# A change to a kernel

A Trainium2 kernel in raw Bass. Each change is traced through the code before it is run; then its result is given, and at the end why.

## The inputs

From the reference program:

~~~python
D_MODEL = 2048
BATCH = 1
SEQ = 512
DEPTH = 1
DEC_BATCH = 8
DEC_SEQ = 1
PAST_LEN = 2048
PAGE_SIZE = 128
HEAD_DIM = 64
D_RWKV = D_MODEL // 2
D_ATT = D_MODEL - D_RWKV
D_MIX = D_RWKV + D_ATT
N_RWKV_HEADS = D_RWKV // HEAD_DIM
N_ATT_HEADS = D_ATT // HEAD_DIM
LORA_W = 96
LORA_A = 96
SHIFT_W = 3 * D_RWKV + LORA_W + LORA_A
D_IN = SHIFT_W + D_RWKV + 4 * D_ATT
DIL_PATTERNS = ((128, 1), (512, 4), (2048, 16))
WIN_MAX = max(w for w, _ in DIL_PATTERNS)
BLK = 128
RMS_EPS = 1e-6
GN_EPS = 64e-5
L2_EPS = 1e-12
kernel_name = 'rwkv7_dilated_swa_parallel_heads_step'
_drawn_inputs = setup_inputs
def setup_inputs(seed: int = 0) -> dict:
    key = jax.random.key(seed)
    ks = jax.random.split(key, 24)
    f32 = jnp.float32
    buf = min(WIN_MAX, PAST_LEN)
    nrm = lambda k, shape, s: s * jax.random.normal(k, shape, f32)
    return {
        'x_prompt': nrm(ks[0], (BATCH, SEQ, D_MODEL), 1.0),
        'x_sample': nrm(ks[1], (DEC_BATCH, DEC_SEQ, D_MODEL), 1.0),
        'state_wkv': nrm(ks[2], (DEC_BATCH, N_RWKV_HEADS, HEAD_DIM, HEAD_DIM), 0.3),
        'state_shift': nrm(ks[3], (DEC_BATCH, SHIFT_W), 1.0),
        'cache_k_win': nrm(ks[4], (DEC_BATCH, buf, N_ATT_HEADS, HEAD_DIM), 1.0),
        'cache_v_win': nrm(ks[5], (DEC_BATCH, buf, N_ATT_HEADS, HEAD_DIM), 1.0),
        'norm_w': 1.0 + nrm(ks[6], (D_MODEL,), 0.05),
        'w_in': nrm(ks[7], (D_MODEL, D_IN), D_MODEL ** -0.5),
        'mu_shift': jax.random.uniform(ks[8], (SHIFT_W,), f32, 0.0, 1.0),
        'w0': jax.random.uniform(ks[9], (D_RWKV,), f32, -2.5, 0.5),
        'w_up': nrm(ks[10], (LORA_W, D_RWKV), 0.5 * LORA_W ** -0.5),
        'a0': nrm(ks[11], (D_RWKV,), 0.5),
        'a_up': nrm(ks[12], (LORA_A, D_RWKV), 0.5 * LORA_A ** -0.5),
        'k_k': 0.85 + nrm(ks[13], (D_RWKV,), 0.05),
        'k_a': 1.0 + nrm(ks[14], (D_RWKV,), 0.05),
        'r_k': nrm(ks[15], (N_RWKV_HEADS, HEAD_DIM), 0.1),
        'gn_w': 1.0 + nrm(ks[16], (D_RWKV,), 0.05),
        'gn_b': nrm(ks[17], (D_RWKV,), 0.05),
        'q_norm': 1.0 + nrm(ks[18], (HEAD_DIM,), 0.05),
        'k_norm': 1.0 + nrm(ks[19], (HEAD_DIM,), 0.05),
        'w_out': nrm(ks[20], (D_MIX, D_MODEL), D_MIX ** -0.5),
    }
def setup_inputs(seed=0):
    import zlib
    import numpy as np
    out = dict(_drawn_inputs(seed))
    spreads = {}
    factors = {'k_k': 3.301, 'gn_w': 2.974, 'gn_b': 3.022, 'q_norm': 8.0}
    for name, (base, spread) in spreads.items():
        noise = np.random.default_rng([zlib.crc32(name.encode()), seed]).standard_normal(out[name].shape)
        drawn = base * np.exp(spread * noise) if base else spread * noise
        out[name] = __import__('jax').numpy.asarray(drawn.astype(out[name].dtype))
    for name, factor in factors.items():
        out[name] = (out[name] * factor).astype(out[name].dtype)
    return out
~~~

## The kernel

This version passes the check below. Parts that the changes do not touch are left out, as marked.

~~~python
from contextlib import ExitStack
import numpy as np
import concourse.bass as bass
from concourse import mybir
from concourse.alu_op_type import AluOpType as ALU
ACT = mybir.ActivationFunctionType
F32 = mybir.dt.float32
F32R = mybir.dt.float32r
D = 2048
T = 512
NB = 8
TT = T + NB
HT = TT // 2
HD = 64
DR = D // 2
NH = DR // HD
PAIRS = NH // 2
KT = D // 128
LORA = 96
# ... lines 20 to 23 left out
C = 128
NC = T // C
# ... lines 26 to 37 left out
NPV = len(PV)
ROW_NW = NPV * 8
ROW_MU = ROW_NW + KT
ROW_QK = ROW_MU + 2
ROWS = ROW_QK + 2
# ... lines 43 to 68 left out
    mult = multiplicity(dist)
# ... lines 70 to 79 left out
    at, n = {}, 0
    for k, v in table.items():
        at[k] = (n, n + v.shape[1])
# ... lines 83 to 86 left out
class Steps:
    def __init__(self, names, ahead=True):
        self.first = len(names) if ahead else 0
        self.names = names
        self.n = len(names)
        self.index = {k: j for j, k in enumerate(names)}
        assert len(self.index) == self.n
        self.turn = 0
    def at(self, i, name):
        return i * self.n + (self.first + self.index[name] + 1)
    def start(self, i):
        return i * self.n + self.first
    def one(self, name):
        assert self.names[self.turn % self.n] == name, (self.names[self.turn % self.n], name)
        self.turn += 1
        return 1
# ... lines 103 to 105 left out
    def take(self, *shape):
        n = int(np.prod(shape))
        a = self.base[:, self.pos:self.pos + n]
        self.pos += n
        assert self.pos <= self.size, (self.pos, self.size)
        if len(shape) == 2:
            a = a.rearrange("p (a b) -> p a b", a=shape[0])
        elif len(shape) == 3:
            a = a.rearrange("p (a b c) -> p a b c", a=shape[0], b=shape[1])
        return a
# ... lines 116 to 131 stand in the diff
    assert behind[names[-1]] >= 0, behind[names[-1]]
    out, at = {}, 0
    for k in names:
# ... lines 135 to 137 left out
def build(nc, x_prompt, x_sample, state_wkv, state_shift, cache_k, cache_v, norm_w, w_in, mu_shift,
# ... lines 139 to 142 left out
    xp = x_prompt[0].rearrange("(t p) d -> p t d", p=128)
    xs = x_sample[:, 0, :]
# ... lines 145 to 148 left out
    kp_view = k_p[0].rearrange("(t p) h d -> p t (h d)", p=128)
    vp_view = v_p[0].rearrange("(t p) h d -> p t (h d)", p=128)
    ks_view = k_s[:, 0].rearrange("b h d -> b (h d)")
    vs_view = v_s[:, 0].rearrange("b h d -> b (h d)")
    mix_d = nc.dram_tensor("mix_scratch", (D, TT), F32, kind="Internal").ap()
    with ExitStack() as ctx:
# ... lines 155 to 158 left out
        XH = sb("XH", [128, KT, TT], F32R)
        XL = sb("XL", [128, KT, TT], F32R)
# ... lines 161 to 164 left out
        PT = sb("PT", [128, ROWS])
        SST = sb("SST", [128, 26, NB])
        BIAS = sb("BIAS", [128, 3])
        ARENA_N = 26000
        AREN = sb("AREN", [128, ARENA_N])
        ACC = [ctx.enter_context(nc.psum_tensor(f"acc{j}", [128, 2, 512], F32)) for j in range(2)]
        HB = ctx.enter_context(nc.psum_tensor("head_banks", [128, 4, 512], F32))
        ca = {k: CA[:, a:b] for k, (a, b) in AT_A.items()}
        ident, blk, blkmean = ca["ident"], ca["blk"], ca["blkmean"]
# ... lines 174 to 176 left out
        s_xt = [sem(f"x_landed{t}") for t in range(5)]
# ... lines 178 to 180 left out
        s_half, s_evac = sem("half_multiplied"), sem("tile_evacuated")
        s_zero = sem("pair_buffers_zeroed")
        p_pe, p_act, p_dve, p_pool = sem("pro_pe"), sem("pro_act"), sem("pro_dve"), sem("pro_pool")
        a_pe, a_act, a_dve, a_pool = sem("a_pe"), sem("a_act"), sem("a_dve"), sem("a_pool")
        b_pe, b_act, b_dve, b_pool = sem("b_pe"), sem("b_act"), sem("b_dve"), sem("b_pool")
# ... lines 186 to 189 left out
        o_k, o_v, o_skv = sem("k_out"), sem("v_out"), sem("sample_kv_out")
# ... lines 191 to 196 left out
        o_y = [sem(f"y_out{j}") for j in range(2)]
        pro = Arena(AREN, ARENA_N)
        XTOK = pro.take(5, D)
# ... lines 200 to 206 stand in the diff
        LU = aa.take(2, 128)
        S0 = aa.take(8, HD)
        z_at, z_end = aa.pos, aa.pos + 4 * (TT + 1)
        Z = aa.take(4, TT + 1)
# ... lines 211 to 220 left out
        RHS, U, S = aa.take(2, 128), aa.take(NC, 128), aa.take(NC, 128)
# ... lines 222 to 224 left out
        RV = aa.take(6, HD)
# ... lines 226 to 241 left out
        lo = Arena(AREN, ARENA_N)
        lo.pos = pro.pos
# ... lines 244 to 250 left out
        ZB = Z[:, :, 1:TT + 1]
        assert ba.pos <= z_at
        ba.pos = z_end
        SQ, LN, RNB = ba.take(2, TT), ba.take(2, TT), ba.take(2, TT)
        QP = ba.take(2, TT)
        KN, GGB = ba.take(TT), ba.take(TT)
        KTOK, VTOK = ba.take(QB, 128), ba.take(QB, 128)
        SKV = ba.take(2, 128)
# ... lines 259 to 263 left out
        PRF = PR.rearrange("p b c -> p (b c)")
# ... lines 265 to 268 left out
        KC, VC = ba.take(3, NB, 128), ba.take(3, NB, 128)
        cc = Arena(AREN, ARENA_N)
        YT = cc.take(2, TT)
# ... lines 272 to 283 stand in the diff
                        if (l, s) != (last, "tr")],
                      *[f"{s}{c}" for c in range(NC) for s in ("rhs", "u", "s", "y")],
                      "st", "mean", "var"])
        ACT_A = Steps(["ksq", "sgw", "sga", "sgg", "ln", "rn", "e1", "e2", "g", "dcs", "tail", "vec",
                       "nn01", "nn23", "tokb", "tokk", "tokv", "rv",
                       *[f"{s}{l}" for l in LV for s in ("qt", "tr") if (l, s) != (last, "tr")],
                       *[f"{s}{c}" for c in range(NC) for s in ("rhs", "u")],
# ... lines 291 to 293 left out
        DVE_A = Steps(["gnp", "ssm", "scan", "lcm", "lc0", "gl0", "gl", "t1", "kp", "prod",
                       "kk", "at", "kka", "rt", "bt", "kt", "bon",
                       *half_grams(0, "a"), *half_grams(2, "b"),
                       *[f"{s}{l}" for l in LV for s in ("qt", "xa", "xb", "tr")
                         if (l, s) != (last, "tr")],
                       "s0", "vm", "v8", "p1", "sa", "sw", "s1", "p2", "sb", "p3", "s2", "sc", "p4", "ry", "ye", "s3",
# ... lines 300 to 313 stand in the diff
        DVE_C = Steps(["ya", "yb"], ahead=False)
        span_a, span_b = spread(BEHIND_A, PE_A.names), spread(BEHIND_B, PE_B.names)
        def group_a(i):
            return i * 2 + 1
        def group_b(i):
            return i * 2 + (1 + 2 * PAIRS)
        GROUP_C = 1 + 4 * PAIRS
# ... lines 321 to 325 left out
        def round_half(act, g, k, M=128):
            act.wait_ge(s_w[k % 4], (g + (k // 4 + 1)) * 16)
            if not (isinstance(g, int) and 4 * g + k < 2):
                act.wait_ge(s_half, g * 4 + (k - 1))
            act.activation(WH[:, k % 2, :, 0:M], WR[:, k % 4, :, 0:M], ACT.Copy).then_inc(s_hi, 1)
        def rest_half(pool, g, k, M=128):
# ... lines 332 to 335 left out
            pool.tensor_tensor(WL[:, k % 2, :, 0:M], WR[:, k % 4, :, 0:M],
                               WH[:, k % 2, :, 0:M].bitcast(F32), ALU.subtract).then_inc(s_lo, 1)
        def multiply_unit(pe, g, u, M=128):
            t, kt, k = u // KT, u % KT, u // 8
            if u % 8 == 0:
                pe.wait_ge(s_lo, g * 4 + (k + 1))
            if kt == 0 and not (isinstance(g, int) and 2 * g + t < 2):
                pe.wait_ge(s_evac, g * 2 + (t - 1))
            acc = ACC[t % 2]
            j = kt % 8
            for n, (w, x) in enumerate(((WH, XH), (WH, XL), (WL, XH))):
                for hf in range(2):
                    mm = pe.matmul(acc[0:M, hf, 0:HT], w[:, k % 2, j, 0:M], x[:, kt, hf * HT:(hf + 1) * HT],
                                   start=(kt == 0 and n == 0), stop=(kt == KT - 1 and n == 2))
            if u % 8 == 7:
                mm.then_inc(s_half, 1)
        def evacuate(act, g, t, dst, M=128):
            act.wait_ge(s_half, g * 4 + (2 * t + 2))
            act.activation(dst, ACC[t % 2][0:M, :, 0:HT], ACT.Copy).then_inc(s_evac, 1)
        def two(a):
            return a.rearrange("p (a b) -> p a b", a=2)
        def pe_fill(pe, span, g, name):
            for u in span[name]:
# ... lines 359 to 371 stand in the diff
            return i * n + (1 + count) * n
        block = ctx.enter_context(nc.Block())
        HBF = HB[:, :, :].rearrange("p a b -> p (a b)")
        par_view = PT[:, 0:8 * NPV].rearrange("p (v i) -> p i v", i=8)
        ssp_view = SST[:, 0:24, :].rearrange("p (s i) b -> p i s b", i=8)
        P_ = {k: PAR[:, j:j + 1] for j, k in enumerate(PV[:NPV - 2])}
        eps_rms, eps_gn, ln_back = BIAS[:, 0:1], BIAS[:, 1:2], BIAS[:, 2:3]
        def w_half(off, i, k):
            cols = w_view[:, :, off:off + DR].rearrange("p t (i c) -> p t i c", i=PAIRS)
# ... lines 381 to 393 stand in the diff
            for k in range(8):
                load_half(sp, group_a(0), k, w_half(OFF_A[k // 2], 0, k))
            def lora_up(i):
                if not isinstance(i, int) or i > 0:
                    sp.wait_ge(a_pe, PE_A.at(i - 1, "lora"))
                else:
                    sp.wait_ge(p_pe, PE_P.at(0, f"x{KT - 1}"))
                up = (w_up, a_up)
                for j in range(2):
                    sp.dma_start(LU[0:LORA, j, :], up[j].rearrange("l (i c) -> l i c", i=PAIRS)[:, i, :]).then_inc(s_lu, 16)
# ... lines 404 to 465 left out
            sp.wait_ge(s_half, 4 * GROUP_C)
            mt = mix_d.rearrange("(t p) c -> p t c", p=128)
            for q, (a, b, pairs) in enumerate(((0, KT // 2, 0), (KT // 2, KT - 1, PAIRS - 1), (KT - 1, KT, PAIRS))):
                sp.wait_ge(o_mix, done(0, PAIRS + pairs, 16))
                sp.dma_start(XL[:, a:b, :].bitcast(F32), mt[:, a:b, :]).then_inc(s_mt[q], 16)
            sp.wait_ge(b_pe, PE_B.start(PAIRS))
            sp.wait_ge(b_act, ACT_B.start(PAIRS))
# ... lines 473 to 475 left out
            with sp.Fori(1, D // 256) as m:
                for k in range(4):
                    load_half(sp, m + GROUP_C, k, wo_half(m, k))
                for t in range(2):
                    x_again(m, t)
        @block.gpsimd
# ... lines 482 to 491 stand in the diff
                rest_half(pool, group_a(0), k)
            def pair_a(i, g, ahead=True):
                def feed(name):
                    pool_feed(pool, span_a, g, name, ahead)
                pool.wait_ge(a_act, ACT_A.at(i, "sgg"))
                pool.tensor_tensor(GG, GG, Z[:, 3, 1:TT + 1], ALU.mult).then_inc(a_pool, POOL_A.one("gate"))
                for name in ("lora", "kk", "tail", "bonus", "vec", *GRAMS):
# ... lines 499 to 520 left out
                def feed(name):
                    if fill:
                        pool_feed(pool, span_b, g, name, ahead)
# ... lines 524 to 538 left out
            for k in range(KT):
                pool.wait_ge(c_act, ACT_CP.at(0, f"hi{k}"))
                pool.tensor_tensor(XL[:, k, :], XL[:, k, :].bitcast(F32), XH[:, k, :].bitcast(F32),
                                   ALU.subtract).then_inc(c_pool, 1)
# ... lines 543 to 548 left out
        def _(pe):
# ... lines 550 to 553 left out
            pe.transpose(HB[:, 0, 0:ROWS], ROWT[0:ROWS, :], ident[0:ROWS, 0:ROWS]).then_inc(p_pe, PE_P.one("rows"))
            pe.wait_ge(s_srow, 16)
            for j in range(24):
                pe.transpose(HB[:, 1, NB * j:NB * (j + 1)], SROW[0:NB, 128 * j:128 * (j + 1)], ident[0:NB, 0:NB])
            for j in range(2):
# ... lines 559 to 579 stand in the diff
                    pe.wait_ge(s_evac, 2)
                    for j in range(2):
                        tr = pe.transpose(HB[0:NB + 1, 0, LORA * j:LORA * (j + 1)], ZL[0:LORA, j, T:TT + 1],
                                          ident[0:LORA, 0:LORA])
                    tr.then_inc(p_pe, PE_P.one("ltail"))
                multiply_unit(pe, group_a(0), u)
            pe.wait_ge(p_act, ACT_P.n)
            def pair_a(i, g):
# ... lines 588 to 598 left out
                mm.then_inc(a_pe, PE_A.one("lora"))
# ... lines 600 to 603 left out
                mm.then_inc(a_pe, PE_A.one("kk"))
# ... lines 605 to 607 left out
                mm.then_inc(a_pe, PE_A.one("tail"))
# ... lines 609 to 629 left out
                for n, name in enumerate((*GRAMS, "tokb", "tokk", "tokv", "bcast")):
                    bank = (2 + n) % 4
# ... lines 632 to 654 left out
                for l in LV:
                    nm = NM[(l - 1) % 2]
                    for h in range(2):
                        hn = "ab"[h]
                        bank = (3, 0)[h]
# ... lines 660 to 682 left out
                    for h in range(2):
                        hn = "ab"[h]
                        bank = (1, 2)[h]
# ... lines 686 to 706 left out
                    for h in range(2) if l < last else ():
                        hn = "ab"[h]
                        bank = (3, 0)[h]
# ... lines 710 to 779 left out
            def pair_b(i, g, fills=True):
# ... lines 781 to 789 left out
                mm.then_inc(b_pe, PE_B.one("ssum"))
                fill("ssum")
                pe.wait_ge(b_act, ACT_B.at(i, "ln"))
# ... lines 793 to 795 left out
                mm.then_inc(b_pe, PE_B.one("tokk"))
                for t in range(QB):
                    mm = pe.transpose(HB[:, 1, 128 * t:128 * (t + 1)], ZB[:, 2, 128 * t:128 * (t + 1)], ident)
                mm.then_inc(b_pe, PE_B.one("tokv"))
                fill("tokv")
                pe.transpose(HB[0:NB, 2, 0:128], KN[:, T:TT], ident)
                pe.transpose(HB[0:NB, 2, 128:256], ZB[:, 2, T:TT], ident).then_inc(b_pe, PE_B.one("stok"))
                fill("stok")
                pe.wait_ge(b_dve, DVE_B.at(i, "qs"))
                pe.wait_ge(b_act, ACT_B.at(i, "tokv"))
                for b in range(NB):
                    mm = pe.matmul(HB[:, b // 4, 128 * (b % 4):128 * (b % 4 + 1)], QS[:, b:b + 1].to_broadcast([128, 128]),
                                   ident, start=True, stop=True)
                mm.then_inc(b_pe, PE_B.one("qb"))
                fill("qb")
                def score(j):
                    h, b = JS[j]
                    n = 128 * (b + 1)
                    if j < 2:
                        pe.wait_ge(b_dve, DVE_B.at(i, "pr2"))
                    else:
                        pe.wait_ge(b_dve, DVE_B.at(i, f"mx{j - 2}"))
                    pe.matmul(HB[:, j % 2, 0:n], QP[:, h, 128 * b:128 * (b + 1)], KN[:, 0:n], start=True, stop=True)\
# ... lines 819 to 827 stand in the diff
                        mm = pe.matmul(HB[:, 2, 128 * t:128 * (t + 1)], PP[:, j % 2, 128 * t:128 * (t + 1)],
                                       DG[:, j % 2, :], start=True, stop=True)
                    mm.then_inc(b_pe, PE_B.one(f"t{j}"))
                    fill(f"t{j}")
                    pe.wait_ge(b_act, ACT_B.at(i, f"tp{j}"))
# ... lines 833 to 839 left out
                pe.wait_ge(b_dve, DVE_B.at(i, f"dg{nj - 1}"))
# ... lines 841 to 844 left out
                mm.then_inc(b_pe, PE_B.one("sct"))
# ... lines 846 to 852 left out
                mm.then_inc(b_pe, PE_B.one("pwt"))
                fill("pwt")
                pe.wait_ge(b_act, ACT_B.at(i, "pwc"))
# ... lines 856 to 895 left out
        def _(act):
            act.sem_inc(a_act, ACT_A.n)
            act.sem_inc(b_act, ACT_B.n)
            act.wait_ge(p_dve, DVE_P.at(0, "zrow"))
# ... lines 900 to 905 left out
            act.dma_start(ROWT[ROW_MU:ROW_MU + 2, 0:LORA], mu_shift[3 * DR:SHIFT].rearrange("(i c) -> i c", c=LORA))\
               .then_inc(s_rows, 16)
            for j, v in enumerate((q_norm, k_norm)):
                for h in range(2):
                    act.dma_start(ROWT[ROW_QK + j:ROW_QK + j + 1, HD * h:HD * (h + 1)],
# ... lines 911 to 939 stand in the diff
            evacuate(act, 0, 0, two(ZL[0:LORA, 0, 1:TT + 1]), LORA)
            round_half(act, group_a(0), 0)
            round_half(act, group_a(0), 1)
            evacuate(act, 0, 1, two(ZL[0:LORA, 1, 1:TT + 1]), LORA)
            for k in range(1, 8):
                round_half(act, group_a(0), k + 1)
# ... lines 946 to 949 left out
                if k == 3:
                    act.wait_ge(p_dve, DVE_P.at(0, "lmix"))
                    act.activation(TW[0:LORA, :], ML[0:LORA, 0, :], ACT.Tanh)
                    act.activation(AD[0:LORA, :], ML[0:LORA, 1, :], ACT.Copy).then_inc(p_act, ACT_P.one("tanh"))
                if k == 6:
                    act.wait_ge(p_pe, PE_P.at(0, "ltail"))
                    act.activation(LTAIL[0:NB + 1, :, :], HB[0:NB + 1, 0, 0:2 * LORA].rearrange("p (a b) -> p a b", a=2),
                                   ACT.Copy).then_inc(p_act, ACT_P.one("ltail"))
                    act.wait_ge(p_act, ACT_P.at(0, "ltail"))
# ... lines 959 to 963 left out
            def pair_a(i, g, z_next):
                def feed(name):
# ... lines 966 to 972 stand in the diff
                act.activation(two(A_), HB[:, 2:4, 0:HT], ACT.Sigmoid, bias=P_["a0"]).then_inc(a_act, ACT_A.one("sga"))
                act.wait_ge(s_evac, group_a(i) * 2 + 4)
                act.wait_ge(a_dve, DVE_A.start(i))
                act.activation(GG, Z[:, 3, 1:TT + 1], ACT.Sigmoid).then_inc(a_act, ACT_A.one("sgg"))
                act.preload_act_table_set("natural_log_exp_and_others")
                feed("lora")
                feed("kk")
                act.wait_ge(a_dve, DVE_A.at(i, "ssm"))
                act.activation(SSM, SSM, ACT.Ln, scale=float(2 ** LNS)).then_inc(a_act, ACT_A.one("ln"))
                act.wait_ge(a_act, ACT_A.at(i, "ln"))
                act.activation(RN, SSM, ACT.Exp, scale=-0.5, bias=ln_back).then_inc(a_act, ACT_A.one("rn"))
                act.wait_ge(a_dve, DVE_A.at(i, "gl"))
                act.activation(E1, LC, ACT.Exp, scale=-DEC).then_inc(a_act, ACT_A.one("e1"))
                act.activation(E2, LC, ACT.Exp, scale=DEC).then_inc(a_act, ACT_A.one("e2"))
                act.activation(G, GL, ACT.Exp, scale=-DEC).then_inc(a_act, ACT_A.one("g"))
                act.activation(DCS, SGW[:, T:TT], ACT.Exp, scale=-DEC).then_inc(a_act, ACT_A.one("dcs"))
                act.wait_ge(a_pe, PE_A.at(i, "tail"))
                act.wait_ge(o_tail, done(0, i, 32))
                act.activation(TAIL[0:NB + 1, :, :].rearrange("p a b -> p (a b)"), HB[0:NB + 1, 2, 0:384], ACT.Copy)\
                   .then_inc(a_act, ACT_A.one("tail"))
                act.wait_ge(a_act, ACT_A.at(i, "tail"))
# ... lines 994 to 998 left out
                act.wait_ge(a_pe, PE_A.at(i, "vec"))
                act.activation(VEC[0:NB, :, :].rearrange("p a b -> p (a b)"), HBF[0:NB, 0:768], ACT.Copy)\
                   .then_inc(a_act, ACT_A.one("vec"))
# ... lines 1002 to 1061 left out
            def next_a(i):
                def dst(s):
                    if s == 0:
                        act.wait_ge(a_pool, POOL_A.at(i, "gate"))
                        act.wait_ge(a_pe, PE_A.at(i, "tail"))
# ... lines 1067 to 1071 left out
            def squares(i):
                act.wait_ge(s_evac, group_b(i) * 2 + 2)
                if not isinstance(i, int) or i > 0:
                    act.wait_ge(b_pe, PE_B.at(i - 1, "ssum"))
                for j in range(2):
                    sq = act.activation(SQ[:, j, :], ZB[:, j, :], ACT.Square)
                sq.then_inc(b_sq, 1)
            def mix_tile(k):
                act.wait_ge(s_mt[0 if k < KT // 2 else 1 if k < KT - 1 else 2], 16)
                act.activation(XH[:, k, :], XL[:, k, :].bitcast(F32), ACT.Copy).then_inc(c_act, ACT_CP.one(f"hi{k}"))
            def pair_b(i, g, fills=True):
                def dst(s):
                    if s == 0:
                        act.wait_ge(b_dve, DVE_B.at(i, "gate"))
                        act.wait_ge(b_pe, PE_B.at(i, "stok"))
                    return two(ZB[:, s, :])
# ... lines 1088 to 1098 stand in the diff
                ln.then_inc(b_act, ACT_B.one("ln"))
                act.wait_ge(b_act, ACT_B.at(i, "ln"))
                for j in range(2):
# ... lines 1102 to 1141 stand in the diff
                        if j == 0:
                            round_half(act, GROUP_C, 1)
                        for k in (2 * j, 2 * j + 1):
                            mix_tile(k)
                act.wait_ge(b_dve, DVE_B.at(i, "smx"))
                act.activation(SE[0:16, :], SS_[0:16, :], ACT.Exp, scale=-1.0, bias=SMX[0:16, 0:1])\
                   .then_inc(b_act, ACT_B.one("sex"))
                feed("sct")
                act.wait_ge(b_pe, PE_B.at(i, "pwt"))
                for t, n in enumerate(TS):
                    pw = act.activation(PW[0:n, t, :], HB[0:n, 1, 16 * t:16 * (t + 1)], ACT.Copy)
                pw.then_inc(b_act, ACT_B.one("pwc"))
# ... lines 1154 to 1156 left out
                act.wait_ge(b_pe, PE_B.at(i, "av"))
                for q in range(2):
                    avc = act.activation(PRF[0:16, 512 * q:512 * (q + 1)], HB[0:16, 2 * q, :], ACT.Copy)
                avc.then_inc(b_act, ACT_B.one("avc"))
# ... lines 1161 to 1163 left out
                act.dma_start(mix_d[DR:D, :].rearrange("(i p) t -> i p t", p=128)[i], MIXB).then_inc(o_mix, 16)
# ... lines 1165 to 1178 left out
            def out_pair(m, first=False, more=True):
                def tile_to(t):
                    act.wait_ge(c_pe, m * 2 + (t + 1))
                    return two(YT[:, t, :])
# ... lines 1183 to 1190 stand in the diff
            def store(m):
                yv = yp.rearrange("p t (m u c) -> p t m u c", u=2, c=128)
                ysv = ys.rearrange("b (m u c) -> b m u c", u=2, c=128)
# ... lines 1194 to 1204 left out
            for t in range(2):
                act.wait_ge(o_y[t], 32 * (D // 256) + 32)
        @block.vector
        def _(dve):
            dve.sem_inc(a_dve, DVE_A.n)
            dve.sem_inc(b_dve, DVE_B.n)
            dve.memset(ROWT, 0.0).then_inc(p_dve, DVE_P.one("zrow"))
            dve.memset(SSQ, 1.0)
# ... lines 1213 to 1236 stand in the diff
            dve.memset(ZL[0:LORA, :, 0:1], 0.0).then_inc(p_dve, DVE_P.one("lz"))
            dve.wait_ge(s_evac, 2)
            dve.wait_ge(p_dve, DVE_P.at(0, "lz"))
            dve.tensor_tensor(DL[0:LORA, :, 0:T], ZL[0:LORA, :, 0:T], ZL[0:LORA, :, 1:T + 1], ALU.subtract)\
               .then_inc(p_dve, DVE_P.one("ldiff"))
            dve.wait_ge(p_dve, DVE_P.at(0, "shift"))
            dve.tensor_tensor(DL[0:LORA, :, T:TT], SST[0:LORA, 24:26, :], ZL[0:LORA, :, T + 1:TT + 1], ALU.subtract)\
               .then_inc(p_dve, DVE_P.one("lds"))
            dve.wait_ge(p_dve, DVE_P.at(0, "lds"))
# ... lines 1246 to 1249 left out
            mix.then_inc(p_dve, DVE_P.one("lmix"))
            dve.wait_ge(p_act, ACT_P.n)
            dve.wait_ge(o_ltail, 32)
            dve.wait_ge(s_zero, 1)
            def shift(i, g):
# ... lines 1255 to 1258 left out
                dve.wait_ge(s_evac, g * 2 + 3)
# ... lines 1260 to 1269 left out
            def pair_a(i, next_shift=True):
# ... lines 1271 to 1307 left out
                for h in range(2):
                    rows = slice(HD * h, HD * (h + 1))
# ... lines 1310 to 1312 left out
                for h in range(2):
                    rows = slice(HD * h, HD * (h + 1))
# ... lines 1315 to 1369 left out
                r, w, kq, v, kk, kka = (RV[:, j, :] for j in range(6))
# ... lines 1371 to 1431 left out
            dve.tensor_copy(QW[:, 1:2], PT[:, ROW_QK + 1:ROW_QK + 2]).then_inc(s_zero, 1)
            dve.wait_ge(s_zero, 2)
            dve.wait_ge(s_cb, 16)
            def pair_b(i):
# ... lines 1436 to 1438 left out
                dve.wait_ge(b_act, ACT_B.start(i))
# ... lines 1440 to 1444 left out
                dve.wait_ge(b_act, ACT_B.at(i, "rn"))
                dve.scalar_tensor_tensor(out=KN, in0=ZB[:, 1, :], scalar=QW[:, 1:2], in1=RNB[:, 1, :],
                                         op0=ALU.mult, op1=ALU.mult).then_inc(b_dve, DVE_B.one("kn"))
                for h in range(2):
                    rows = slice(HD * h, HD * (h + 1))
                    qn = dve.scalar_tensor_tensor(out=QP[rows, h, :], in0=ZB[rows, 0, :], scalar=QW[rows, 0:1],
                                                  in1=RNB[rows, 0, :], op0=ALU.mult, op1=ALU.mult)
                qn.then_inc(b_dve, DVE_B.one("qn"))
                after("qn")
                for h in range(2):
# ... lines 1455 to 1460 stand in the diff
                dve.wait_ge(s_krow, done(1, i, 16))
                for t, n in enumerate(TS):
                    if t:
                        after(f"rd{t - 1}")
                    dve.tensor_tensor(PR[0:n, :, :].rearrange("p b c -> p (b c)"),
                                      KC[0:n, t, :, :].rearrange("p b c -> p (b c)"), HBF[0:n, 0:NB * 128], ALU.mult)\
# ... lines 1467 to 1470 left out
                def largest(j):
                    h, b = JS[j]
                    n = 128 * (b + 1)
                    dve.wait_ge(b_pe, PE_B.at(i, f"s{j}"))
                    if j == 0:
                        dve.wait_ge(b_pool, POOL_B.at(i, "bt"))
                    if j >= 2:
                        dve.wait_ge(b_act, ACT_B.at(i, f"ex{j - 2}"))
                    dve.sem_inc(s_passed, 1)
                    dve.tensor_tensor_reduce(out=SC2[:, j % 2, 0:n], in0=HB[:, j % 2, 0:n],
                                             in1=BTB[:, h, T - n:T], scale=-1.0, scalar=3e38,
# ... lines 1482 to 1491 stand in the diff
                    dve.tensor_tensor_reduce(out=PP[:, j % 2, 0:n], in0=EE[:, j % 2, 0:n], in1=cb["mult"][:, T - n:T],
                                             scale=1.0, scalar=0.0, op0=ALU.mult, op1=ALU.add,
                                             accum_out=ZS[:, j:j + 1]).then_inc(b_dve, DVE_B.one(f"pm{j}"))
                    after(f"pm{j}")
                    dve.reciprocal(RZ[:, j:j + 1], ZS[:, j:j + 1]).then_inc(b_dve, DVE_B.one(f"rz{j}"))
# ... lines 1497 to 1502 stand in the diff
                dve.tensor_tensor_reduce(out=SS_[0:16, :], in0=HB[0:16, 0, 0:NS], in1=BTS[0:16, :], scale=-1.0,
                                         scalar=3e38, op0=ALU.add, op1=ALU.min, accum_out=SMX[0:16, 0:1])\
                   .then_inc(b_dve, DVE_B.one("smx"))
                dve.wait_ge(b_act, ACT_B.at(i, "sex"))
                dve.tensor_tensor_reduce(out=SP_[0:16, :], in0=SE[0:16, :], in1=cb["smult"][0:16, :], scale=1.0,
# ... lines 1508 to 1514 left out
                dve.wait_ge(b_pe, PE_B.at(i, f"o{nj - 1}"))
                dve.wait_ge(o_mix, done(PAIRS, i, 16))
                dve.tensor_tensor(MIXB[:, 0:T], HB[:, 3, :], GGB[:, 0:T], ALU.mult).then_inc(b_dve, DVE_B.one("mixp"))
                dve.wait_ge(b_pe, PE_B.at(i, "avt"))
                for h in range(2):
                    rows = slice(HD * h, HD * (h + 1))
# ... lines 1521 to 1554 left out
~~~

## The check

Each version is built for the chip and then run in the instruction-level simulator with its race detector on. The run must end, and the outputs must be finite and agree with the reference within bounds. A version can fail by a data race, a semaphore race, a deadlock, NaN or inf, wrong values, a read of memory that it has not written, or a refusal by the build. The simulator fills memory that was never written with NaN and refuses most reads of bytes that still belong to an earlier tile. The race detector takes semaphore waits and drains, with what follows from them, as order. Queue order serves between TensorE's matmuls and transposes, except in the row-tile case below; on another engine it does not order a compute instruction's write after an earlier compute instruction's read, whatever the distance. It also counts as data races, when nothing orders them, two engines on one PSUM bank and 32-partition quadrant, reads included; two matmuls from different row tiles of one tiling mode into one bank and quadrant; and two Pool instructions in which different Q7 cores both read or both write the same 16 partitions, the cores being counted from each operand's start partition. A wait on an engine's compute instruction covers its earlier compute instructions. Most reads of SBUF or PSUM bytes last written under another tensor's name are refused, padding included.

## Change 1, to the kernel above

~~~diff
--- before.py
+++ after.py
@@ -116,16 +116,16 @@
 LV = range(1, LEVELS)
 GRAMS = ("gb0", "gk0", "gb1", "gk1", "nn01", "gb2", "gk2", "gb3", "gk3", "nn23")
 UNITS = 4 * KT
-BEHIND_A = {"lora": 4, "kk": 3, "tail": 3, "bonus": 8, "vec": 2, "bcast": 4,
+BEHIND_A = {"lora": 4, "kk": 3, "tail": 3, "bonus": 10, "vec": 1, "nn01": 1, "bcast": 3,
             **{f"tr{l}{h}": 1 for l in LV for h in "ab" if l < LEVELS - 1}, "qt6b": 1, "dx6b": 1,
-            **{f"{s}{c}": 1 for c in range(NC) for s in ("rhs", "u", "s", "y")},
-            "st": 2, "mean": 3}
+            **{f"{s}{c}": 1 for c in range(NC) for s in ("rhs", "u", "s")},
+            "y0": 2, "y1": 2, "y2": 2, "y3": 1, "st": 2, "mean": 3}
 QB = T // 128
 JS = [(h, b) for h in range(2) for b in range(QB)]
-BEHIND_B = {"ssum": 7, "tokv": 1, "stok": 1, "qb": 10,
-            **{f"s{j}": (2, 2, 2, 1)[j % QB] for j in range(len(JS))},
-            **{f"t{j}": (2, 2, 4, 3)[j % QB] for j in range(len(JS))},
-            "sct": 2, "pwt": 2, "av": 2}
+BEHIND_B = {"ssum": 6, "tokv": 2, "stok": 2, "qb": 13,
+            **{f"s{j}": (1, 1, 2, 2)[j % QB] for j in range(len(JS))},
+            **{f"t{j}": (1, 2, 2, 3)[j % QB] for j in range(len(JS))},
+            "sct": 4, "pwt": 3, "av": 2}
 def spread(behind, names):
     behind = dict(behind)
     behind[names[-1]] = behind.get(names[-1], 0) + UNITS - sum(behind.values())
@@ -200,7 +200,6 @@
         ROWT = pro.take(128)
         SROW = pro.take(SHIFT)
         SSQ = pro.take(16)
-        XF = pro.take(2, TT)
         SQJ = pro.take(D)
         aa = Arena(AREN, ARENA_N)
         TW, AD = aa.take(TT), aa.take(TT)
@@ -272,12 +271,11 @@
         XR, XRS = cc.take(2, 4, 128), cc.take(2, 128)
         YO, YOS = cc.take(2, 4, 128), cc.take(2, 128)
         PE_P = Steps(["rows", "shift", *[f"x{k}" for k in range(KT)], "ltail"], ahead=False)
-        ACT_P = Steps([*[f"sq{t}" for t in range(5)], "ln", "rs",
-                       *[f"xf{k}" for k in range(KT)], "tanh", "ltail"], ahead=False)
-        DVE_P = Steps(["zrow", "bias", "rows", "shift", *[f"xn{t}" for t in range(5)],
-                       *[x for k in range(KT) for x in ([f"hi{k}"] + ([f"lo{k}"] if k % 2 else []))],
+        ACT_P = Steps([*[f"{s}{t}" for t in (4, 0, 1, 2, 3) for s in ("sq", "ln", "rs")],
+                       *[f"hi{k}" for k in range(KT)], "tanh", "ltail"], ahead=False)
+        DVE_P = Steps(["zrow", "bias", "xn4", "xn0", "xn1", "xn2", "xn3", "rows", "shift",
+                       *[f"lo{k}" for k in range(KT)],
                        "lz", "ldiff", "lds", "lmix"], ahead=False)
-        POOL_P = Steps([f"lo{k}" for k in range(0, KT, 2)], ahead=False)
         last = LEVELS - 1
         PE_A = Steps(["lora", "kk", "tail", "bonus", "vec", *GRAMS, "tokb", "tokk", "tokv", "bcast",
                       *[f"{s}{l}{h}" for l in LV for s in ("qt", "dx", "tr") for h in "ab"
@@ -300,14 +298,14 @@
                        "yc", "yn", "yb", "ym"])
         POOL_A = Steps(["gate", *[f"nm{l}" for l in LV if l < last]])
         nj = len(JS)
-        seq = ["s0"] + [x for j in range(nj) for x in ([f"s{j + 1}"] if j + 1 < nj else []) + [f"t{j}", f"o{j}"]]
+        two_on = lambda s, j: [f"{s}{j + 2}"] if j + 2 < nj else []
+        seq = ["s0", "s1"] + [x for j in range(nj) for x in two_on("s", j) + [f"t{j}", f"o{j}"]]
         PE_B = Steps(["ssum", "tokk", "tokv", "stok", "qb", *seq, "sct", "pwt", "av", "avt"])
-        ACT_B = Steps(["sgg", "ln", "rn", "tokk", "tokv", "stok",
-                       *[x for j in range(nj) for x in (f"ex{j}", f"tp{j}")], "sex", "pwc", "avc"])
+        ACT_B = Steps(["ln", "rn", "tokk", "tokv", "stok", "sgg", "ex0", "ex1",
+                       *[x for j in range(nj) for x in [f"tp{j}"] + two_on("ex", j)], "sex", "pwc", "avc"])
         DVE_B = Steps(["sl", "kn", "qn", "qs", "gate",
                        *[x for t in range(3) for x in (f"pr{t}", f"rd{t}")],
-                       "mx0", *[x for j in range(nj) for x in
-                                ([f"mx{j + 1}"] if j + 1 < nj else []) + [f"pm{j}", f"rz{j}", f"dg{j}"]],
+                       "mx0", "mx1", *[x for j in range(nj) for x in [f"pm{j}", f"rz{j}", f"dg{j}"] + two_on("mx", j)],
                        "smx", "spm", "srz", "spn", "mixp", "mixs"])
         POOL_B = Steps(["bt", "bts"])
         ACT_CP = Steps([*[f"hi{k}" for k in range(KT)]], ahead=False)
@@ -359,13 +357,13 @@
                 multiply_unit(pe, g, u)
         def act_feed(act, span, g, name, dst, ahead=True):
             for u in span[name]:
-                if u % 8 == 4 and (ahead or u // 8 < 7):
+                if u % 8 == 1 and (ahead or u // 8 < 7):
                     round_half(act, g, u // 8 + 1)
                 if u % KT == KT - 1:
                     evacuate(act, g, u // KT, dst(u // KT))
         def pool_feed(pool, span, g, name, ahead=True):
             for u in span[name]:
-                if u % 8 == 4 and (ahead or u // 8 < 7):
+                if u % 8 == 1 and (ahead or u // 8 < 7):
                     rest_half(pool, g, u // 8 + 1)
         half_t = lambda a: a.rearrange("b (i h) (c v) k -> i b (h c) v k", i=PAIRS, v=8)
         def done(count, i, n):
@@ -381,13 +379,13 @@
             return cols[:, 8 * (k % 2):8 * (k % 2) + 8, i, :]
         @block.sync
         def _(sp):
+            sp.dma_start(XTOK[0:NB, 4, :], xs).then_inc(s_xt[4], 16)
+            for t in range(4):
+                sp.dma_start(XTOK[:, t, :], xp[:, t, :]).then_inc(s_xt[t], 16)
             sp.dma_start(CA[:, :], const_a).then_inc(s_const, 16)
             for s, n in ((o_tail, 32), (o_state, 32), (o_mix, 16), (o_sst, 16), (o_k, 16), (o_v, 16), (o_skv, 32),
                          (s_krow, 16), (s_vrow, 16), (c_dve, 2), (c_pe, 2), (o_y[0], 32), (o_y[1], 32)):
                 sp.sem_inc(s, n)
-            for t in range(4):
-                sp.dma_start(XTOK[:, t, :], xp[:, t, :]).then_inc(s_xt[t], 16)
-            sp.dma_start(XTOK[0:NB, 4, :], xs).then_inc(s_xt[4], 16)
             for k in range(4):
                 src = w_view[:, 8 * (k % 2):8 * (k % 2) + 8, 3 * DR + LORA * (k // 2):3 * DR + LORA * (k // 2 + 1)]
                 load_half(sp, 0, k, src)
@@ -482,10 +480,6 @@
         def _(pool):
             pool.sem_inc(a_pool, POOL_A.n)
             pool.sem_inc(b_pool, POOL_B.n)
-            for k in range(0, KT, 2):
-                pool.wait_ge(p_dve, DVE_P.at(0, f"hi{k}"))
-                pool.tensor_tensor(XL[:, k, :], XF[:, k % 2, :], XH[:, k, :].bitcast(F32),
-                                   ALU.subtract).then_inc(p_pool, POOL_P.one(f"lo{k}"))
             for k in range(4):
                 rest_half(pool, 0, k, LORA)
             for k in range(9):
@@ -559,21 +553,23 @@
                 tr = pe.transpose(HB[0:LORA, 1, NB * (24 + j):NB * (25 + j)],
                                   SROW[0:NB, 3 * DR + LORA * j:3 * DR + LORA * (j + 1)], ident[0:NB, 0:NB])
             tr.then_inc(p_pe, PE_P.one("shift"))
-            for k in range(KT):
+            for k in range(KT + 2):
                 b = k % 2
-                if k == 0:
-                    pe.wait_ge(p_dve, DVE_P.at(0, "xn4"))
-                if k < 2:
-                    pe.wait_ge(p_dve, DVE_P.at(0, "shift"))
-                else:
-                    pe.wait_ge(p_act, ACT_P.at(0, f"xf{k - 2}"))
-                for t in range(4):
-                    pe.transpose(HB[:, 2 * b, 128 * t:128 * (t + 1)], XTOK[:, t, 128 * k:128 * (k + 1)], ident)
-                pe.transpose(HB[:, 2 * b + 1, 0:NB], XTOK[0:NB, 4, 128 * k:128 * (k + 1)], ident[0:NB, 0:NB])\
-                    .then_inc(p_pe, PE_P.one(f"x{k}"))
-            pe.wait_ge(p_dve, DVE_P.at(0, f"lo{KT - 1}"))
-            pe.wait_ge(p_pool, POOL_P.n)
-            for u in range(2 * KT):
+                if k < KT:
+                    if k == 0:
+                        pe.wait_ge(p_dve, DVE_P.at(0, "xn3"))
+                    if k < 2:
+                        pe.wait_ge(p_dve, DVE_P.at(0, "shift"))
+                    else:
+                        pe.wait_ge(p_dve, DVE_P.at(0, f"lo{k - 2}"))
+                    for t in range(4):
+                        pe.transpose(HB[:, 2 * b, 128 * t:128 * (t + 1)], XTOK[:, t, 128 * k:128 * (k + 1)], ident)
+                    pe.transpose(HB[:, 2 * b + 1, 0:NB], XTOK[0:NB, 4, 128 * k:128 * (k + 1)], ident[0:NB, 0:NB])\
+                        .then_inc(p_pe, PE_P.one(f"x{k}"))
+                if k >= 2:
+                    pe.wait_ge(p_dve, DVE_P.at(0, f"lo{k - 2}"))
+                    multiply_unit(pe, 0, k - 2, LORA)
+            for u in range(KT, 2 * KT):
                 multiply_unit(pe, 0, u, LORA)
             for u in range(UNITS):
                 if u == 2 * KT:
@@ -819,9 +815,10 @@
                         .then_inc(b_pe, PE_B.one(f"s{j}"))
                     fill(f"s{j}")
                 score(0)
+                score(1)
                 for j, (h, b) in enumerate(JS):
-                    if j + 1 < nj:
-                        score(j + 1)
+                    if j + 2 < nj:
+                        score(j + 2)
                     pe.wait_ge(b_dve, DVE_B.at(i, f"dg{j}"))
                     pe.wait_ge(b_act, ACT_B.at(i, f"tp{j - 1}" if j else "stok"))
                     for t in range(b + 1):
@@ -911,29 +908,27 @@
                                   v.rearrange("(a c) -> a c", a=1)).then_inc(s_rows, 16)
             act.dma_start(SROW[0:NB, :], state_shift).then_inc(s_srow, 16)
             act.wait_ge(p_dve, DVE_P.at(0, "bias"))
-            for t in range(5):
+            act.preload_act_table_set("natural_log_exp_and_others")
+            for t in (4, 0, 1, 2, 3):
                 m = 128 if t < 4 else NB
                 act.wait_ge(s_xt[t], 16)
-                if t:
-                    act.wait_ge(p_act, ACT_P.at(0, f"sq{t - 1}"))
+                if t < 4:
+                    act.wait_ge(p_act, ACT_P.at(0, f"sq{(t - 1) % 5}"))
                 act.activation(SQJ[0:m, :], XTOK[0:m, t, :], ACT.Square, accum_out=SSQ[0:m, t:t + 1])\
                    .then_inc(p_act, ACT_P.one(f"sq{t}"))
-            act.wait_ge(p_act, ACT_P.at(0, "sq4"))
-            act.activation(SSQ[:, 5:10], SSQ[:, 0:5], ACT.Ln, bias=eps_rms, scale=1.0 / D)\
-               .then_inc(p_act, ACT_P.one("ln"))
-            act.wait_ge(p_act, ACT_P.at(0, "ln"))
-            act.activation(SSQ[:, 10:15], SSQ[:, 5:10], ACT.Exp, scale=-0.5).then_inc(p_act, ACT_P.one("rs"))
+                act.wait_ge(p_act, ACT_P.at(0, f"sq{t}"))
+                act.activation(SSQ[0:m, 5 + t:6 + t], SSQ[0:m, t:t + 1], ACT.Ln, bias=eps_rms[0:m], scale=1.0 / D)\
+                   .then_inc(p_act, ACT_P.one(f"ln{t}"))
+                act.wait_ge(p_act, ACT_P.at(0, f"ln{t}"))
+                act.activation(SSQ[0:m, 10 + t:11 + t], SSQ[0:m, 5 + t:6 + t], ACT.Exp, scale=-0.5)\
+                   .then_inc(p_act, ACT_P.one(f"rs{t}"))
             round_half(act, 0, 0, LORA)
             round_half(act, 0, 1, LORA)
+            act.wait_ge(p_dve, DVE_P.at(0, "rows"))
             for k in range(KT):
                 act.wait_ge(p_pe, PE_P.at(0, f"x{k}"))
-                act.wait_ge(p_dve, DVE_P.at(0, "rows"))
-                if k >= 2:
-                    act.wait_ge(p_dve, DVE_P.at(0, ("hi", "lo")[k % 2] + str(k - 2)))
-                    if k % 2 == 0:
-                        act.wait_ge(p_pool, POOL_P.at(0, f"lo{k - 2}"))
-                act.activation(XF[:, k % 2, :], HBF[:, 1024 * (k % 2):1024 * (k % 2) + TT], ACT.Copy,
-                               scale=PT[:, ROW_NW + k:ROW_NW + k + 1]).then_inc(p_act, ACT_P.one(f"xf{k}"))
+                act.activation(XH[:, k, :], HBF[:, 1024 * (k % 2):1024 * (k % 2) + TT], ACT.Copy,
+                               scale=PT[:, ROW_NW + k:ROW_NW + k + 1]).then_inc(p_act, ACT_P.one(f"hi{k}"))
             round_half(act, 0, 2, LORA)
             round_half(act, 0, 3, LORA)
             act.wait_ge(p_dve, DVE_P.at(0, "lz"))
@@ -966,7 +961,6 @@
                     act_feed(act, span_a, g, name, z_next)
                 act.preload_act_table(ACT.Sigmoid)
                 act.wait_ge(a_mix, DVE_M.at(i, "mix"))
-                act.wait_ge(a_pe, PE_A.at(i - 1, "var"))
                 act.activation(KSQ, M3[:, 1], ACT.Square, scale=P_["k_k"]).then_inc(a_act, ACT_A.one("ksq"))
                 act.wait_ge(a_pe, PE_A.at(i, "lora"))
                 act.activation(two(SGW), HB[:, 0:2, 0:HT], ACT.Sigmoid, bias=P_["w0"]).then_inc(a_act, ACT_A.one("sgw"))
@@ -1088,11 +1082,7 @@
                 def feed(name):
                     if fills:
                         act_feed(act, span_b, g, name, dst, ahead=True)
-                act.preload_act_table(ACT.Sigmoid)
                 act.wait_ge(b_dve, DVE_B.start(i))
-                act.wait_ge(s_evac, group_b(i) * 2 + 4)
-                act.activation(GGB, ZB[:, 3, :], ACT.Sigmoid).then_inc(b_act, ACT_B.one("sgg"))
-                act.preload_act_table_set("natural_log_exp_and_others")
                 act.wait_ge(b_pe, PE_B.at(i, "ssum"))
                 for j in range(2):
                     ln = act.activation(two(LN[:, j, :]), HB[:, 2 * j:2 * j + 2, 0:HT], ACT.Ln, bias=eps_rms)
@@ -1102,40 +1092,51 @@
                     rn = act.activation(RNB[:, j, :], LN[:, j, :], ACT.Exp, scale=-0.5)
                 rn.then_inc(b_act, ACT_B.one("rn"))
                 feed("ssum")
-                for name, bank, dstk, view, o in (("tokk", 0, KTOK, kp_view, o_k), ("tokv", 1, VTOK, vp_view, o_v)):
+                tokens = (("tokk", 0, KTOK, kp_view, o_k), ("tokv", 1, VTOK, vp_view, o_v))
+                for name, bank, dstk, view, o in tokens:
                     act.wait_ge(b_pe, PE_B.at(i, name))
                     act.wait_ge(o, done(0, i, 16))
                     act.activation(dstk.rearrange("p a b -> p (a b)"), HB[:, bank, :], ACT.Copy)\
                        .then_inc(b_act, ACT_B.one(name))
-                    act.wait_ge(b_act, ACT_B.at(i, name))
-                    act.dma_start(view.rearrange("p t (i c) -> p t i c", i=PAIRS)[:, :, i, :], dstk).then_inc(o, 16)
-                feed("tokv")
                 act.wait_ge(b_pe, PE_B.at(i, "stok"))
                 act.wait_ge(o_skv, done(0, i, 32))
                 act.wait_ge(s_krow, done(0, i, 16))
                 act.wait_ge(s_vrow, done(0, i, 16))
                 act.activation(SKV[0:NB, :, :].rearrange("p a b -> p (a b)"), HB[0:NB, 2, 0:256], ACT.Copy)\
                    .then_inc(b_act, ACT_B.one("stok"))
+                feed("tokv")
                 act.wait_ge(b_act, ACT_B.at(i, "stok"))
-                act.dma_start(ks_view.rearrange("b (i c) -> b i c", i=PAIRS)[:, i, :], SKV[0:NB, 0, :]).then_inc(o_skv, 16)
-                act.dma_start(vs_view.rearrange("b (i c) -> b i c", i=PAIRS)[:, i, :], SKV[0:NB, 1, :]).then_inc(o_skv, 16)
                 if not isinstance(i, int) or i > 0:
                     act.wait_ge(b_dve, DVE_B.start(i))
                     act.wait_ge(b_pe, PE_B.start(i))
                 act.dma_start(KC[96:97, 1, :, :], SKV[0:NB, 0, :]).then_inc(s_krow, 16)
+                act.preload_act_table(ACT.Sigmoid)
+                act.wait_ge(s_evac, group_b(i) * 2 + 4)
+                act.activation(GGB, ZB[:, 3, :], ACT.Sigmoid).then_inc(b_act, ACT_B.one("sgg"))
+                act.preload_act_table_set("natural_log_exp_and_others")
+                feed("stok")
                 act.dma_start(VC[96:97, 1, :, :], SKV[0:NB, 1, :]).then_inc(s_vrow, 16)
-                feed("stok")
+                for name, bank, dstk, view, o in tokens:
+                    act.dma_start(view.rearrange("p t (i c) -> p t i c", i=PAIRS)[:, :, i, :], dstk).then_inc(o, 16)
+                act.dma_start(ks_view.rearrange("b (i c) -> b i c", i=PAIRS)[:, i, :], SKV[0:NB, 0, :]).then_inc(o_skv, 16)
+                act.dma_start(vs_view.rearrange("b (i c) -> b i c", i=PAIRS)[:, i, :], SKV[0:NB, 1, :]).then_inc(o_skv, 16)
                 feed("qb")
-                feed("s0")
-                for j, (h, b) in enumerate(JS):
-                    n = 128 * (b + 1)
-                    if j + 1 < nj:
-                        feed(f"s{j + 1}")
+                def exps(j):
+                    n = 128 * (JS[j][1] + 1)
                     act.wait_ge(b_dve, DVE_B.at(i, f"mx{j}"))
                     act.activation(EE[:, j % 2, 0:n], SC2[:, j % 2, 0:n], ACT.Exp, scale=-1.0, bias=MX[:, j:j + 1])\
                        .then_inc(b_act, ACT_B.one(f"ex{j}"))
+                for j in range(2):
+                    feed(f"s{j}")
+                    exps(j)
+                for j, (h, b) in enumerate(JS):
+                    n = 128 * (b + 1)
+                    if j + 2 < nj:
+                        feed(f"s{j + 2}")
                     act.wait_ge(b_pe, PE_B.at(i, f"t{j}"))
                     act.activation(PTR[:, j % 2, 0:n], HB[:, 2, 0:n], ACT.Copy).then_inc(b_act, ACT_B.one(f"tp{j}"))
+                    if j + 2 < nj:
+                        exps(j + 2)
                     feed(f"t{j}")
                     feed(f"o{j}")
                     if not fills and j < 7:
@@ -1183,8 +1184,8 @@
                 if not first:
                     round_half(act, m + GROUP_C, 1)
                 round_half(act, m + GROUP_C, 2)
+                round_half(act, m + GROUP_C, 3)
                 evacuate(act, m + GROUP_C, 0, tile_to(0))
-                round_half(act, m + GROUP_C, 3)
                 if more:
                     round_half(act, m + GROUP_C, 4)
                 evacuate(act, m + GROUP_C, 1, tile_to(1))
@@ -1213,24 +1214,22 @@
             dve.memset(BIAS[:, 0:1], RMS_EPS)
             dve.memset(BIAS[:, 1:2], GN_EPS)
             dve.memset(BIAS[:, 2:3], 0.5 * LNS * float(np.log(2.0))).then_inc(p_dve, DVE_P.one("bias"))
+            for t in (4, 0, 1, 2, 3):
+                m = 128 if t < 4 else NB
+                dve.wait_ge(p_act, ACT_P.at(0, f"rs{t}"))
+                dve.tensor_scalar(XTOK[0:m, t, :], XTOK[0:m, t, :], SSQ[0:m, 10 + t:11 + t], None, ALU.mult)\
+                   .then_inc(p_dve, DVE_P.one(f"xn{t}"))
             dve.wait_ge(p_pe, PE_P.at(0, "rows"))
             dve.tensor_copy(PT[:, :], HB[:, 0, 0:ROWS]).then_inc(p_dve, DVE_P.one("rows"))
             dve.wait_ge(p_pe, PE_P.at(0, "shift"))
             dve.tensor_copy(SST[:, 0:24, :], HB[:, 1, 0:24 * NB].rearrange("p (s b) -> p s b", b=NB))
             dve.tensor_copy(SST[0:LORA, 24:26, :], HB[0:LORA, 1, 24 * NB:26 * NB].rearrange("p (s b) -> p s b", b=NB))\
                .then_inc(p_dve, DVE_P.one("shift"))
-            dve.wait_ge(p_act, ACT_P.at(0, "rs"))
-            for t in range(5):
-                m = 128 if t < 4 else NB
-                dve.tensor_scalar(XTOK[0:m, t, :], XTOK[0:m, t, :], SSQ[0:m, 10 + t:11 + t], None, ALU.mult)\
-                   .then_inc(p_dve, DVE_P.one(f"xn{t}"))
             for k in range(KT):
-                dve.wait_ge(p_act, ACT_P.at(0, f"xf{k}"))
-                dve.tensor_copy(XH[:, k, :], XF[:, k % 2, :]).then_inc(p_dve, DVE_P.one(f"hi{k}"))
-                if k % 2:
-                    dve.wait_ge(p_dve, DVE_P.at(0, f"hi{k}"))
-                    dve.tensor_tensor(XL[:, k, :], XF[:, 1, :], XH[:, k, :].bitcast(F32), ALU.subtract)\
-                       .then_inc(p_dve, DVE_P.one(f"lo{k}"))
+                dve.wait_ge(p_act, ACT_P.at(0, f"hi{k}"))
+                dve.scalar_tensor_tensor(out=XL[:, k, :], in0=HBF[:, 1024 * (k % 2):1024 * (k % 2) + TT],
+                                         scalar=PT[:, ROW_NW + k:ROW_NW + k + 1], in1=XH[:, k, :].bitcast(F32),
+                                         op0=ALU.mult, op1=ALU.subtract).then_inc(p_dve, DVE_P.one(f"lo{k}"))
             dve.wait_ge(p_pe, PE_P.at(0, f"x{KT - 1}"))
             dve.memset(Z[:, :, 0:1], 0.0)
             dve.memset(ARP, 0.0).then_inc(s_zero, 1)
@@ -1455,6 +1454,7 @@
                     rows = slice(HD * h, HD * (h + 1))
                     qs = dve.tensor_copy(QS[rows, :], QP[rows, h, T:TT])
                 qs.then_inc(b_dve, DVE_B.one("qs"))
+                dve.wait_ge(b_act, ACT_B.at(i, "sgg"))
                 dve.tensor_tensor(GGB, GGB, ZB[:, 3, :], ALU.mult).then_inc(b_dve, DVE_B.one("gate"))
                 dve.wait_ge(b_pe, PE_B.at(i, "qb"))
                 dve.wait_ge(s_kc, (i + 1) * 48)
@@ -1482,10 +1482,9 @@
                                              op0=ALU.add, op1=ALU.min, accum_out=MX[:, j:j + 1])\
                        .then_inc(b_dve, DVE_B.one(f"mx{j}"))
                 largest(0)
+                largest(1)
                 for j, (h, b) in enumerate(JS):
                     n = 128 * (b + 1)
-                    if j + 1 < nj:
-                        largest(j + 1)
                     dve.wait_ge(b_act, ACT_B.at(i, f"ex{j}"))
                     if j >= 2:
                         dve.wait_ge(b_pe, PE_B.at(i, f"t{j - 2}"))
@@ -1497,6 +1496,8 @@
                     after(f"rz{j}")
                     dve.tensor_scalar(DG[:, j % 2, :], ident, RZ[:, j:j + 1], None, ALU.mult)\
                        .then_inc(b_dve, DVE_B.one(f"dg{j}"))
+                    if j + 2 < nj:
+                        largest(j + 2)
                 dve.wait_ge(b_pe, PE_B.at(i, "sct"))
                 dve.wait_ge(b_pool, POOL_B.at(i, "bts"))
                 dve.sem_inc(s_passed, 1)
~~~

### Trace

1. The hunks in order.
 - The BEHIND tables redistribute units, and `nn01` gets one.
 - `XF` leaves the arena, so `SQJ` and `lo` move down 1040 floats.
 - Step lists are reordered and `POOL_P` goes.
 - PE_B, ACT_B and DVE_B run scores two ahead.
 - Rounding moves from `u % 8 == 4` to 1.
 - x loads precede the constants.
 - Pool's low parts go.
 - PE interleaves x transposes (HB) with group 0 units (ACC).
 - Scores run two ahead on PE.
 - ACT does per-tile statistics (`SSQ`) and writes `XH` directly.
 - The `var` wait before `KSQ` goes.
 - `sgg` and the output DMAs move inside pair_b.
 - `out_pair` swaps a round and an evacuation.
 - DVE scales early and computes `XL` from PSUM; it gets a wait on `sgg`, and `largest` runs two ahead.

2. Unit sums. A: 4+3+3+10+1+1+3=25; tr1..tr5 for two heads 10, qt6b and dx6b 2, rhs/u/s 12, y 7, st 2, mean 3: 61, leaving 3 for `var`. B: 23, scores 12, t 16, then 9: 60, leaving 4 for `avt`. Both remainders satisfy the assertion. `nn01` gets A unit 21, which has neither a rounding (17, 25) nor an evacuation (15, 31), so an ACT feed for it would be empty. Pool's printed list has `*GRAMS`; the PE fill line is left out.

3. Arena. XTOK 10240, ROWT to 10368, SROW (3264) to 13632, SSQ to 13648, SQJ to 15696, where `lo` starts (before: 16736). Z is 1808 to 3892, inside XTOK. Could its memset meet a live read? It waits for x15, the last XTOK reader. `LU` waits for x15 too. `lo` starts exactly at SQJ's end. The place of `ARP` is left out; trouble with `lo` would need it in the narrow moved range.

4. Statistics. Trips are t=4,0,1,2,3. sq4 needs no earlier SQJ; t=0 waits for `sq{(0-1)%5}` = sq4, t=1 for sq0. Each ln waits for its sq, each rs for its ln. With m=8 only rows 0:8 of columns 4, 9 and 14 are touched, and DVE reads the same rows after rs4. DVE's in-place scaling follows the square's read. The list order sq4, ln4, rs4, sq0 matches the calls. `BIAS` and the SSQ memset are closed by the wait on `bias`.

5. Is PSUM protected between ACT, DVE and PE? k=0: PE waits for xn3 and shift (which follows rows in DVE_P), writes banks 0,1; ACT hi0 waits for x0 and, once, for rows; DVE lo0 waits for hi0 and reads the same 520 columns. k=1 uses banks 2,3. k=2 waits for lo0 before banks 0,1 are rewritten, and lo0 implies hi0. k=15 waits for lo13. No two engines share a bank at once. DVE has one PSUM input and one SBUF input, both from partition 0, which the Trainium skill's PSUM page permits; the F32R output and the bitcast read of XH match the old use.

6. Interleaved units. At k=2, unit 0 waits for lo0 (XH 0 and XL 0 present) and s_lo>=1. ACT queues rounds 0 and 1 before the hi loop, so half 0 does not wait for x. k=9 does unit 7 and raises s_half to 1; k=10 does unit 8 with s_lo>=2. k=17 does unit 15 after lo15. Then 16..31 run; unit 16 needs s_lo 3 from round 2, which ACT issues after hi15 and whose s_half>=1 is met. No cycle. The accumulation stays in ACC[0] while transposes go to HB, so no written-bits of its group are cleared.

7. Rounding at u=8k+1. Round k+1 waits for s_half=4g+k, reached by unit 8k-1, which PE has already issued. Unit 8k+8 needs it seven units later. For A, round 1 is in lora and unit 8 in tail; round 2 in tail (unit 9), unit 16 in bonus. For B, unit 1 in ssum; unit 9 in stok; unit 16 in qb. Pool's feed order in pair_b is partly left out, but the rounding units 25, 33, 41, 49, 57 fall in s2, t2, t4, t7, pwt, whose order is the same in the old and new sequences.

8. ACT now waits for `stok` before feed("tokv"). Can PE be stuck before stok? Units 6 and 7 need only half 0, already in use. No. `stok` follows tokk and tokv, so the later DMAs of KTOK, VTOK and SKV are covered by the wait on `stok`.

9. `sgg` after ln: does tile 2 of ZB lose its order for PE's tokv? Its evacuation is an earlier ACT instruction, so the `ln` wait covers it. GGB is written after DVE_B.start(i), and DVE gate now waits for sgg. The next evacuation of tile 0 waits for gate, hence for the reads of ZB[:,3]. Gate needs only sgg, which precedes feed("qb"); no loop.

10. Two ahead. s0 and s1 wait for pr2 and use banks 0 and 1. s2 waits for mx0. mx2 waits for s2 and ex0, so SC2[0] is free; ex2 waits for mx2, which follows pm0, so EE[0] is free. ACT order tp0, ex2 agrees with PE order s2, t0. pm2 waits for t0, freeing PP[0]; DG follows it. Middle: s5 waits for mx3, and t3 for dg3 and tp2. Last: s7 waits for mx5; after t6 and t7 nothing is two ahead. dg7 follows mx7, so banks 0 and 1 are free for sct. PTR[j%2] is rewritten after t{j}, behind o{j-2}.

11. Removed `var` wait before KSQ: the kk matmul of i-1 is its reader, and ACT meets later a_pe steps in pair i-1. An alias with an operand of var, and the order supplied by mix, lie in left-out lines; nothing printed shows a fault.

12. `out_pair`: round 3 waits for s_half 4m'+2, the same count that evacuation 0 needs, so the swap cannot block PE. The x DMAs keep one semaphore each, and PE's use of constants is still semaphore based.

13. Nothing fails on the printed lines. The riskiest new access is DVE's PSUM read for XL against PE's rewrite of the bank, closed by `pe.wait_ge(p_dve, DVE_P.at(0, f"lo{k - 2}"))`. The remaining risk is the dropped `var` wait, with a data race as its likely form. A pass is forecast.

Verdict before the run: it passes the check (chance of passing: 77 in 100).

### Result

The version passed the check.

## Why change 1 passed

A near version failed with a data race:

~~~text
RaceCondition: Single-core race (core 0)
WRITE(AREN) without proper synchronization with prior op WRITE(AREN) which is DVE instruction #751, but this WRITE is only synchronized with DVE instructions through #746.
Prior Instruction I-6264 : DVE TensorTensor out=[dt.float32@AREN_set+8572:[[26000, 128], [1, 520]]] in=[dt.float32@AREN_set+8572:[[26000, 128], [1, 520]], dt.float32@AREN_set+3372:[[26000, 128], [1, 520]]] op=AluOpType.mult  update:S[b_dve]++1
[cut]
~~~

From that version to this one:

~~~diff
--- before.py
+++ after.py
@@ -1455,4 +1455,5 @@
                     qs = dve.tensor_copy(QS[rows, :], QP[rows, h, T:TT])
                 qs.then_inc(b_dve, DVE_B.one("qs"))
+                dve.wait_ge(b_act, ACT_B.at(i, "sgg"))
                 dve.tensor_tensor(GGB, GGB, ZB[:, 3, :], ALU.mult).then_inc(b_dve, DVE_B.one("gate"))
                 dve.wait_ge(b_pe, PE_B.at(i, "qb"))
~~~

The place that could most easily have broken is the order of the two writes of `GGB`. The change moves `act.activation(GGB, ZB[:, 3, :], ACT.Sigmoid)` from before `ln` to after the key-row DMA that follows `stok`. `ACT_B` now runs ln, rn, tokk, tokv, stok, sgg.

Before the change, DVE's wait on `rn` also covered `sgg`, since a wait on an engine's compute instruction covers its earlier compute instructions. Now `rn` is the second step and `sgg` the sixth, so that cover is gone. The added `dve.wait_ge(b_act, ACT_B.at(i, "sgg"))` restores it before the multiply that reads and rewrites `GGB`.

The near version lacks only that wait. Its prior instruction reads 8572 and 3372 and writes 8572. `ZB[:, 3]` starts at 1808 + 3·521 + 1 = 3372, and `GGB` at 3892 + 4·1040 + 520 = 8572, so this is the `gate` multiply. The later write is cut from the message; it is likely the moved sigmoid. It was ordered only through DVE #746 while the gate is #751. Two `qn` and two `qs` instructions precede the gate, which makes #746 likely `kn`.

The deciding rule is the check's: only semaphore waits and drains, with what follows from them, order two engines. The Trainium skill's architecture page agrees that engines synchronize only through semaphores.

On a chip. No chip run of this version is shown, and a pass in the simulator leaves that open.

The trace in hindsight. The forecast was right. Step 9 decided it: "DVE gate now waits for sgg" is the line whose removal gives the near version's race. It did not spell out that the old wait on `rn` had covered `sgg`. Step 13 ranked the PSUM read for `XL` as riskiest; the failing run concerns `GGB`, which step 9 had already closed.

Recounted: 61 and 60 units with remainders 3 and 4, `SQJ` ending at 15696, `Z` from 1808 to 3892, rounding units 25, 33, 41, 49, 57 in s2, t2, t4, t7, pwt. 

Steps 2, 3, 7, 11 and 12 rested partly on left-out lines. The pass settles for the checker the doubts on the dropped `var` wait, the moved `lo` range and Pool's feeds.

To carry over. When a producer is moved later in its engine's step list, check each consumer whose wait names a step that used to come after it. If that step now comes before the producer, that wait no longer covers it, and the consumer needs another cover, such as a wait on the producer itself.
